# A change to a kernel

A Trainium2 kernel in raw Bass. Each change is traced through the code before it is run; then its result is given, and at the end why.

## The inputs

From the reference program:

~~~python
D_MODEL = 1024
BATCH = 1
SEQ = 512
DEPTH = 2
GRID_W = 64
CTX_LEN = 256
N_MIXERS = 2
RMS_EPS = 1e-6
RW_HEAD = 64
RW_WIDTH = D_MODEL
RW_HEADS = RW_WIDTH // RW_HEAD
W_LORA = 64
A_LORA = 64
RW_IN_COLS = 4 * RW_WIDTH + 2 * (W_LORA + A_LORA)
RW_MIX_COLS = 3 * RW_WIDTH + 2 * (W_LORA + A_LORA)
GN_EPS = 64e-5
DA_HEADS = 8
DA_HEAD = 64
DA_VHEAD = 2 * DA_HEAD
DA_QW = DA_HEADS * 2 * DA_HEAD
DA_VW = DA_HEADS * DA_VHEAD
DA_GW = DA_VW
DA_IN_COLS = 2 * DA_QW + DA_VW + DA_GW
SUBLN_EPS = 1e-5
ROPE_THETA = 10000.0
ROPE_FREQS = DA_HEAD // 4
Q_BLOCK = 128
N_A = (DEPTH + 1) // 2
N_B = DEPTH // 2
EPS = 1e-6
N_MOD = 9
GROUP_W = 256
MIX_W = 4 * GROUP_W
FNET_HEADS = 4
FNET_HD = GROUP_W // FNET_HEADS
MLA_HEADS = 4
QK_NOPE = 64
QK_ROPE = 32
AXIS_ROPE = QK_ROPE // 2
V_HD = 64
Q_RANK = 192
KV_RANK = 128
ROPE_BASE = 10000.0
SGU_HEADS = 4
SGU_HD = GROUP_W // SGU_HEADS
SGU_CHUNK = 128
POOL_WINDOWS = (2, 4, 8, 16)
POOL_GROUPS = len(POOL_WINDOWS)
D_FF = 2816
OFF_F = 0
def setup_inputs(seed=0):
    out = dict(first_inputs(seed))
    for name, value in second_inputs(seed + 1).items():
        if name != "x":
            out[name + "_2"] = value
    return out
def setup_inputs(seed=0):
    import zlib
    import numpy as np
    out = dict(_drawn_inputs(seed))
    spreads = {}
    factors = {'norm_g': 6.042,
     'rw_w2': 44.588,
     'rw_a0': 7.036,
     'rw_a2': 7.198,
     'rw_gn_g': 64.0,
     'rw_gn_b': 64.0,
     'da_qn': 42.377,
     'da_kn': 49.826,
     'da_lam': 8.0,
     'da_subln': 177.336,
     'ctx_2': 64.0,
     'c_ctx_2': 20.191,
     'g_ffn1_2': 21.368,
     'g_q_2': 200.0,
     'w_uq_2': 10.314,
     'g_kv_2': 200.0,
     'g_sgu_2': 29.208,
     'b_sgu_2': 200.0,
     's_pool_2': 22.52,
     'g_ffn2_2': 22.216,
     'rw_kk': 6.877,
     'b_ada_2': 8.0,
     'w13_ffn1_2': 4.157,
     'w2_ffn1_2': 4.194,
     'g_mix_2': 6.58,
     'w_in_2': 2.972,
     'w_fnet_2': 23.799,
     'w_ukv_2': 3.398,
     'w_sgu_2': 8.0,
     'w_pool_2': 8.0,
     'w_out_2': 2.939,
     'w13_ffn2_2': 4.161,
     'w2_ffn2_2': 4.17}
    for name, (base, spread) in spreads.items():
        noise = np.random.default_rng([zlib.crc32(name.encode()), seed]).standard_normal(out[name].shape)
        drawn = base * np.exp(spread * noise) if base else spread * noise
        out[name] = jnp.asarray(drawn.astype(out[name].dtype))
    for name, factor in factors.items():
        out[name] = (out[name] * factor).astype(out[name].dtype)
    return out
~~~

## The kernel

This version passes the check below. Parts that the changes do not touch are left out, as marked.

~~~python
import math
from contextlib import ExitStack
import concourse.bass as bass
import numpy as np
from concourse import mybir
from concourse.alu_op_type import AluOpType as ALU
F32 = mybir.dt.float32
F32R = mybir.dt.float32r
ACT = mybir.ActivationFunctionType
AX = mybir.AxisListType.X
P = 128
D = 1024
# ... lines 13 to 17 left out
CH = 64
NCH = T // CH
# ... lines 20 to 23 left out
FT = D_FF // P
# ... lines 25 to 30 left out
LATC = LAT // CH
# ... lines 32 to 35 left out
def constant_tables():
    t = {}
    row, col = np.arange(P)[:, None], np.arange(P)[None, :]
    t["ident"] = (row == col).astype(np.float32)
    t["head_ones"] = (row // HD == col // HD).astype(np.float32)
# ... lines 41 to 53 left out
def wkv_tables():
    t = {}
    row, col = np.arange(P)[:, None] % CH, np.arange(CH)[None, :]
    f = lambda ms: np.concatenate(ms, 1).astype(np.float32)
    def level(n):
        low = (row // (2 * n) == col // (2 * n)) & (row % (2 * n) >= n) & (col % (2 * n) < n)
        up = (col // (2 * n) == row // (2 * n)) & (col % (2 * n) >= n) & (row % (2 * n) < n)
        return up, low
    up1, low1 = level(1)
    t["mask_kb"] = f([col > row, col >= row, row > col, row >= col])
    t["mask_bb"] = -f([up1, col >= row, low1, row >= col])
    t["levels"] = f([m for n in INV_LEVELS for m in level(n)])
    t["eye"] = f([row == col])
    t["chunk_reset"] = np.tile((np.arange(T) % CH != 0).astype(np.float32), (P, 1))
# ... lines 68 to 89 left out
    for name, L in (("dft_lat", LAT), ("dft_ctx", CTX)):
# ... lines 91 to 93 left out
        both = np.stack([np.cos(a) * s, -np.sin(a) * s], 0).reshape(2, L // P, P, L)
# ... lines 95 to 97 left out
        for c0, L in BOTH:
# ... lines 99 to 104 left out
    out, at = {}, 0
# ... lines 106 to 121 left out
SIGNALS = (
    "ada_columns_taken", "ada_row_copied0", "ada_row_done0", "ada_tile_out0", "ada_transposed0", "ada_w_ready0",
    "ada_w_ready1", "am_done", "am_masked", "as_done", "as_ready", "attn_ready", "attn_t_ready", "attn_t_ready_act",
# ... lines 125 to 129 left out
    "lam_loaded", "lam_ready", "lam_row", "lam_sums", "latents_copied", "latents_done", "log_decay_ready",
# ... lines 131 to 142 left out
    "w_ready0", "w_ready1", "x_ready", "xz_done", "y2_done", "y2_ready", "y_done", "y_ready", "z_done", "z_masked",
)
SHARED = {
# ... lines 146 to 155 left out
    "half_gate_ready": "am_done",
# ... lines 157 to 162 left out
    "silu_a_ready0": "am_masked",
# ... lines 164 to 170 left out
    "w_hi_ready0": "as_done",
    "w_lo_ready0": "as_ready",
    "wkv_consts_loaded": "scores_done",
    "x_hi_ready": "block_ready",
    "x_lo_ready": "bonus_ready",
    "x_loaded": "ada_w_ready1",
# ... lines 177 to 182 stand in the diff
    "w_sums_made": "t_ready",
    "products_copied": "x_ready",
    "products_added": "u_copied",
}
# ... lines 187 to 190 left out
    def at(self, i, k):
        return self.per * i + (self.base + k)
# ... lines 193 to 195 left out
    def mark(self, ins, sig=None):
        sig = sig or self.own
        ins.then_inc(sig.h, 1)
        self.count[sig] = self.count.get(sig, 0) + 1
        return sig
    def __call__(self, ins, sig=None):
        sig = self.mark(ins, sig)
        self.eng.wait_ge(sig.h, sig.at(self.i, self.count[sig]))
    def end(self, before={}):
        for sig, n in self.count.items():
            n -= before.get(sig, 0)
            assert n == sig.per, f"{sig.name}: {n} a turn, stated {sig.per}"
class RowNorm:
    def __init__(self, K, C, at, buf):
        self.K, self.C, self.at, self.buf = K, C, at, [b[:, 0:C] for b in buf]
        sig = K.sig
# ... lines 212 to 228 left out
    def spread(self, pe):
        pe.wait_ge(self.acc_ready.h, self.acc_ready.at(0, KT - 1))
        mm, PS, at = self.K.nc.tensor.matmul, self.K.PS, self.at
# ... lines 232 to 235 left out
        for b in range(self.C // P):
            ins = mm(PS[:, at + b * P:at + b * P + P], self.rec[:, b:b + 1].broadcast_to([P, P]), self.K.const("ident"), start=True, stop=True)
# ... lines 238 to 242 left out
class Kernel:
    def __init__(self, nc, stack, dram):
# ... lines 245 to 256 left out
        self.PS = stack.enter_context(nc.psum_tensor("banks", [P, 8 * PSUM_BANK], F32))
# ... lines 258 to 279 left out
    def prefetch(self, sp, n, src):
        sp.dma_start(self.land[n], src).then_inc(self.sig(f"w_ready{n}", 16).h, 16)
    def sig(self, name, per=1):
        s = self.signals[name]
        s.per = per
        return s
# ... lines 286 to 292 left out
        at, n = self.const_at[name]
        return self.consts[:, at:at + n]
    def par(self, name):
        at, n = PARAM_AT[name]
# ... lines 297 to 300 left out
        out, at = [], 0
# ... lines 302 to 306 left out
    def opening(self):
# ... lines 308 to 324 left out
        bank = lambda b, n=512: PS[:, b * 512:b * 512 + n]
        row_bank, turn_bank, rstd_bank = bank(6, P), bank(7, P), 4
        mm, tt = nc.tensor.matmul, nc.vector.tensor_tensor
        sig = self.sig
# ... lines 329 to 362 left out
        with nc.Block() as block:
# ... lines 364 to 372 left out
            def _(pe):
# ... lines 374 to 394 left out
                for b in range(NB):
                    ins = mm(bank(rstd_bank, T)[:, b * P:b * P + P], rec[:, b:b + 1].broadcast_to([P, P]), ident, start=True, stop=True)
# ... lines 397 to 408 left out
            def _(act):
# ... lines 410 to 413 left out
                def take_rows(n):
# ... lines 415 to 417 left out
                    nc.scalar.copy(rows[:, n % 2], row_bank).then_inc(rows_copied.h, 1)
# ... lines 419 to 432 left out
                nc.scalar.copy(U[:, 1, 1:1 + LAT], bank(2))
                nc.scalar.copy(U[:, 1, LAT + 3:T + 3], bank(3, CTX))
            @block.vector
            def _(dve):
                L = Chain(dve, own)
                def add_bias(n):
                    dve.wait_ge(turned.h, turned.at(n, 1))
                    L(tt(mods[:, 4 * n:4 * n + 4], turn_bank.rearrange("p (j c) -> p j c", c=32)[:, :, 0:2],
                         bias[:, 4 * n:4 * n + 4].unsqueeze(2).broadcast_to([P, 4, 2]), ALU.add), added)
# ... lines 442 to 454 left out
                L(nc.vector.scalar_tensor_tensor(A, scale, 1.0, gain.unsqueeze(2).broadcast_to([P, KT, 2]), ALU.add, ALU.mult), gain_ready)
# ... lines 456 to 470 left out
    def linear(self, name, x, segs, gate, C_norm, norm_at, also):
        nc, PS, X = self.nc, self.PS, self.x3(self.X)
        C, G = segs[-1][0] + segs[-1][1], 4
# ... lines 474 to 479 left out
        src = self.dram[name]
        norm_buf = [self.arena[:, 20480 + T * n:20480 + T * n + T] for n in range(3)]
        norm = RowNorm(self, C_norm, norm_at, norm_buf)
        sig, mm = self.sig, nc.tensor.matmul
# ... lines 484 to 486 left out
        bank = lambda m, c0, n: PS[:, 2 * (m % 4) * 512 + c0:2 * (m % 4) * 512 + c0 + n]
        halves = lambda k: slice(2 * k, 2 * k + 2)
        with nc.Block() as block:
            @block.sync
            def _(sp):
                for dst, from_, ready in also["first"]:
                    sp.dma_start(dst, from_).then_inc(ready.h, 16)
                for g in range(2, G):
                    sp.wait_ge(w_lo.h, w_lo.at(0, 2 + g))
                    sp.dma_start(land[g], src[g]).then_inc(w_ready[g % 2].h, 16)
# ... lines 497 to 529 left out
            def _(act):
                def split(g):
# ... lines 532 to 534 left out
                    nc.scalar.copy(WH[:, g % 2], land[g]).then_inc(w_hi.h, 1)
# ... lines 536 to 539 left out
                for k in range(KT):
                    if k % 2 == 0:
                        nc.scalar.copy(WH[:, 0, halves(k // 2)], land[0][:, halves(k // 2)]).then_inc(w_hi.h, 1)
                    nc.scalar.copy(YH[:, k], x[:, k]).then_inc(y_hi.h, 1)
# ... lines 544 to 585 left out
    def ffn(self, layer, which, segs, m, gain, tag, following):
        nc, PS, X = self.nc, self.PS, self.x3(self.X)
        C = segs[-1][0] + segs[-1][1]
# ... lines 589 to 658 left out
        tt, stt, mm = nc.vector.tensor_tensor, nc.vector.scalar_tensor_tensor, nc.tensor.matmul
        bank = lambda b, n=H: PS[:, b * 512:b * 512 + n]
        spans = [(0, C)] if C <= 512 else [(0, H), (H, H)]
        sig = self.sig
# ... lines 663 to 676 left out
        def raw(q):
# ... lines 678 to 683 left out
        with nc.Block() as block:
            @block.sync
            def _(sp):
                for n, (kind, u, j) in list(enumerate(loads))[2:]:
                    sp.wait_ge(wlo.h, wlo.at(0, last_slot[n - 2] + 1))
                    if kind == "g":
                        src = self.dram[f"w13_{which}"][layer, u // (FT // 2), u % (FT // 2)].rearrange("p k n -> p (k n)")
                    else:
                        src = self.dram[f"w2_{which}"][layer, 2 * u + j]
                    sp.dma_start(land[n % 2], src).then_inc(w_ready[n % 2].h, 16)
                if following:
                    sp.wait_ge(wlo.h, wlo.at(0, Q))
                for n, src in enumerate(following):
                    self.prefetch(sp, n, src)
# ... lines 698 to 774 left out
            def _(act):
                def split(q):
# ... lines 777 to 784 left out
                    nc.scalar.copy(SH[:, q % RING], raw(q)).then_inc(whi.h, 1)
                def gate_half(u, h, src):
                    if u >= 2:
                        act.wait_ge(glo.h, glo.at(0, u - 1))
                    nc.scalar.activation(SG[u % 2][:, h * H:h * H + H], src, ACT.Silu).then_inc(sil_ready.h, 1)
                def g_high(u):
# ... lines 791 to 794 left out
                    nc.scalar.copy(GH[:, u % GR], SG[u % 2]).then_inc(ghi.h, 1)
                def x_sums(at):
                    act.wait_ge(sums_made.h, sums_made.at(0, at + 1))
                    if at < 4:
                        nc.scalar.copy(AH[:, S1:S4 + 1, at], X123).then_inc(sums_hi.h, 1)
                    else:
                        act.wait_ge(slot_done.h, slot_done.at(0, ended("g", PLAIN - 1, 3)))
                        nc.scalar.copy(AH[:, S3], F4[:, :, 0:H]).then_inc(sums_hi.h, 1)
                def copy_product(u, x):
                    nc.scalar.copy(x, bank(bank_no("g", u, 0))).then_inc(copied.h, 1)
# ... lines 805 to 844 left out
                for k in range(KT):
# ... lines 846 to 851 left out
                    nc.scalar.copy(pair_of(AH, k), halves(F[k])).then_inc(hi_ready.h, 1)
# ... lines 853 to 862 left out
            def _(dve):
                def split(q):
# ... lines 865 to 868 left out
                    tt(SL[:, q % RING], raw(q), SH[:, q % RING].bitcast(F32), ALU.subtract).then_inc(wlo.h, 1)
                    if not strassen or part not in (P1, P2, P5, P7):
                        return
                    b11, b21, _, b12, _, _, b22 = [raw(begin[kind, u] + x) for x in range(7)]
# ... lines 873 to 939 left out
                stt(A, scale, 1.0, gain.unsqueeze(2).broadcast_to([P, KT, 2]), ALU.add, ALU.mult).then_inc(gain_ready.h, 1)
# ... lines 941 to 1009 left out
    def rwkv(self):
# ... lines 1011 to 1014 left out
        mask_kb, mask_bb = self.const("mask_kb"), self.const("mask_bb").rearrange("p (x n) -> p x n", n=CH)
        levels = self.const("levels").rearrange("p (l n) -> p l n", n=2 * CH)
        two = lambda ap: ap.rearrange("p (d n) -> p d n", d=2)
        chunks = lambda ap: ap.rearrange("p (c n) -> p c n", n=CH)
# ... lines 1019 to 1022 left out
        KR = a[6].rearrange("p (w d n) -> p w d n", w=2, n=T)
        Kt, Rt, kb, bb = KR[:, 0], KR[:, 1], two(a[7]), two(a[8])
# ... lines 1025 to 1039 left out
        MK = [t.rearrange("p (b h d w n) -> p b h d w n", b=3, h=2, d=2, w=2) for t in (MK0, MK1)]
        XR = [t.rearrange("p (b d w h n) -> p b d w h n", b=3, d=2, w=2, h=2) for t in (XR0, XR1)]
# ... lines 1042 to 1051 left out
        bank = lambda b, n=512: PS[:, b * 512:b * 512 + n]
        banks2 = lambda b: PS[:, b * 512:b * 512 + 1024].rearrange("p (h n) -> p h n", n=512)
        half = lambda x: slice(HD * x, HD * x + HD)
        tok = lambda ch: slice(ch * CH, ch * CH + CH)
        bds = [(b, d) for b in range(3) for d in range(2)]
        tiles = [(x, y) for x in range(2) for y in range(2)]
        sig = self.sig
        w_ready, lw_ready, pads, more_ready = sig("pair_w_ready", 16), sig("lora_w_ready", 16), sig("pads_zeroed"), sig("pair_params_ready")
        proj_done, u_copied, gate_ready = sig("proj_done", 4), sig("u_copied", 3), sig("gate_silu_ready")
        lora_done, rates_ready, fac_ready = sig("lora_done", 4), sig("rates_ready", 4), sig("rate_gains_ready", 2)
        ls_ready, exp_ready = sig("log_decay_ready", 2), sig("exps_ready", 4)
        k_ready, r_ready, v_ready = sig("k_ready"), sig("r_ready"), sig("v_ready")
        ksq_ready, kss_done, kstd_ready = sig("k_square_ready"), sig("k_sum_done"), sig("k_norm_ready")
        krec_ready, kbc_done, kkn_ready = sig("k_rstd_ready"), sig("k_rstd_broadcast", 2), sig("k_normed")
# ... lines 1066 to 1071 stand in the diff
        hat_done, hat_ready = sig("hat_done", 4), sig("hat_ready", 4)
        g_done, g_ready = sig("g_done", 4), sig("g_ready", 2)
        y_done, y_ready, y2_done, y2_ready = sig("y_done", 4), sig("y_ready", 2), sig("y2_done", 4), sig("y2_ready", 2)
        mn_done, block_ready = sig("mn_done", 8), sig("block_ready", 2)
        o_done, o_copied, rt_ready, mk_summed = sig("o_done", 16), sig("o_copied", 2), sig("rt_ready", 2), sig("mk_summed", 2)
# ... lines 1077 to 1089 left out
        mods = self.mods[:, 32:96].rearrange("p (t c) -> p t c", c=2)
        U_in, tmp_in = self.carve(rest, [3 * 772, 772])
        U_in = U_in.rearrange("p (j n) -> p j n", n=772)
        X3 = self.x3(self.X)
# ... lines 1094 to 1100 stand in the diff
        lora_bank = lambda i, q: (2, 4, 2 if i else 0, 4 if i else 2)[q]
        with nc.Block() as block:
            @block.sync
            def _(sp):
# ... lines 1105 to 1113 left out
                for n in range(ADA):
# ... lines 1115 to 1118 left out
                    src = self.dram["ada_w0"][4 + n] if n < 2 else self.dram["ada_w1"][n - 2]
                    sp.dma_start(ada_w[n % 2], src).then_inc(ada_ready[n % 2].h, 16)
# ... lines 1121 to 1124 left out
            @block.gpsimd
            def _(pool):
                zero = lambda n: eps[:, 4:5].unsqueeze(2).broadcast_to([P, 3, n])
                for pad in (U[:, :, 0:1], U[:, :, LAT + 1:LAT + 3], U[:, :, T + 3:T + 4]):
# ... lines 1129 to 1136 stand in the diff
            def _(pe):
                def project(i, j):
                    b, col = proj_bank[j], columns_of[j]
                    for c0, n in BOTH:
                        for kt in range(KT):
                            ins = mm(PS[:, b * 512 + c0:b * 512 + c0 + n], Wp[:, kt, col * P:col * P + P], HN[:, kt, c0:c0 + n],
# ... lines 1143 to 1154 left out
                def head_sum(b, src, done):
                    for c0, n in BOTH:
                        ins = mm(PS[:, b * 512 + c0:b * 512 + c0 + n], blk, src[:, c0:c0 + n], start=True, stop=True)
# ... lines 1158 to 1160 left out
                def head_stats(b, src, done):
                    for n in range(NB):
                        ins = mm(bank(b)[:, 2 * n:2 * n + 2], src[:, n * P:n * P + P], blk[:, 0:P:HD], start=True, stop=True)
                    ins.then_inc(done.h, 1)
                    yield 1.3
                def broadcast(b, stat, done):
                    for n in range(NB):
                        for h in range(2):
                            ins = mm(PS[half(h), b * 512 + n * P:b * 512 + n * P + P], stat[:, 2 * n + h:2 * n + h + 1].broadcast_to([P, HD]),
# ... lines 1170 to 1173 left out
                def beside_scan(i, nxt, gn):
# ... lines 1175 to 1224 left out
                    pe.wait_ge(bsq_ready.h, bsq_ready.at(nxt, 1))
                    yield from head_sum(6, bp, bsum_done)
# ... lines 1227 to 1244 left out
                def beside_last_scan(i):
# ... lines 1246 to 1256 left out
                    yield from tile_turn(1)
                    pe.wait_ge(orec_ready.h, orec_ready.at(i - 1, 1))
                    yield from broadcast(2, orec, obc_done)
                    for n in range(2, 5):
# ... lines 1261 to 1269 stand in the diff
                                     src[half(h), d, t], KR[half(h), :, d, t], start=True, stop=True)
                            if q == 3:
                                ins.then_inc(am_done.h, 1)
                def inverse_seed(i, e):
                    for n, (b, d) in enumerate(bds):
                        for h, c in tiles:
                            t = tok(2 * (3 * e + b) + c)
                            ins = mm(bank(4 * e + 2 + h)[half(c), n * CH:n * CH + CH], Kt[half(h), d, t], bb[half(h), d, t],
                                     start=True, stop=True)
                            if n == 5:
                                ins.then_inc(as_done.h, 1)
                def level_z(i, e):
                    for n, (b, d) in enumerate(bds):
                        for c, h in tiles:
                            ins = mm(bank(4 * e + c)[half(h), n * CH:n * CH + CH], As[e][half(c), h, b, d], XR[e][half(c), b, d, 0, h],
                                     start=True, stop=True)
                            if n == 5:
                                ins.then_inc(z_done.h, 1)
                def level_t(i, e):
                    for n, (b, d) in enumerate(bds):
                        ins = nc.tensor.transpose(bank(4 * e + 2, 768)[:, n * P:n * P + P],
                                                  XR[e][:, b, d, 0].rearrange("p h n -> p (h n)"), ident)
                    ins.then_inc(t_done.h, 1)
                def level_xz(i, e):
                    for n, (b, d) in enumerate(bds):
                        for h, c in tiles:
                            ins = mm(bank(4 * e + h)[half(c), n * CH:n * CH + CH], Ts[e][half(h), b, d, c], Zs[e][half(h), c, b, d],
                                     start=True, stop=True)
                            if n == 5:
                                ins.then_inc(xz_done.h, 1)
                def time_major(i, e, b):
                    sl = slice((3 * e + b) * P, (3 * e + b + 1) * P)
                    for n, src in enumerate((Kt[:, 0, sl], Kt[:, 1, sl], v[:, sl])):
                        ins = nc.tensor.transpose(bank(4 * e + 2)[:, n * P:n * P + P], src, ident)
                    ins.then_inc(tr_done.h, 1)
                def time_major_hats(i, e, bs, bnk):
                    for m, b in enumerate(bs):
                        sl = slice((3 * e + b) * P, (3 * e + b + 1) * P)
                        for n, src in enumerate((kb[:, 0, sl], kb[:, 1, sl], bb[:, 0, sl], bb[:, 1, sl])):
                            ins = nc.tensor.transpose(bank(bnk + m)[:, n * P:n * P + P], src, ident)
                    ins.then_inc(hat_done.h, 1)
                def g_products(i, e):
                    for n, (b, d, h) in enumerate((b, d, h) for b, d in bds for h in range(2)):
                        for c in range(2):
                            ins = mm(bank(4 * e + 2, 768)[half(c), n * CH:n * CH + CH], MK[e][half(c), b, h, d, 0], Vt[e][half(c), b, h],
# ... lines 1315 to 1317 left out
                def y_products(i, e, bs, done):
                    ns = [(b, d, h) for b in bs for d in range(2) for h in range(2)]
                    for b, d, h in ns:
                        n = 4 * b + 2 * d + h
                        for c in range(2):
                            ins = mm(bank(4 * e, 1536)[half(c), n * P:n * P + P], XR[e][half(c), b, d, 0, h],
# ... lines 1324 to 1326 left out
                def transitions(i, e):
                    for n, (b, d) in enumerate(bds):
                        for c, h in tiles:
                            mm(bank(4 * e + c)[half(h), n * CH:n * CH + CH], GK[e][half(c), b, d, h, 1], kbb[e][half(c), b, 2 + d, h],
                               start=True, stop=True)
                        for c, h in tiles:
                            mm(bank(4 * e + 2 + c)[half(h), n * CH:n * CH + CH], kbb[e][half(c), b, d, h], Vt[e][half(c), b, h],
                               start=True, stop=False)
                        for c, h in tiles:
                            ins = mm(bank(4 * e + 2 + c)[half(h), n * CH:n * CH + CH], kbb[e][half(c), b, 2 + d, h],
# ... lines 1337 to 1339 left out
                def outputs(i):
                    for e in range(2):
# ... lines 1342 to 1345 left out
                        for b in range(3):
                            for c, h in tiles:
                                mm(bank(2 + c)[half(h), b * CH:b * CH + CH], Vt[e][half(c), b, h], MK[e][half(c), b, h, 0, 1],
                                   start=True, stop=False)
                            for d in range(2):
                                for c, h in tiles:
                                    ins = mm(bank(2 + c)[half(h), b * CH:b * CH + CH], GK[e][half(c), b, d, h, 0], XR[e][half(c), b, d, 1, h],
# ... lines 1353 to 1356 left out
                        for n, (b, d) in enumerate(bds):
                            for c, h in tiles:
                                ins = mm(bank(4 + c)[half(h), n * CH:n * CH + CH], GK[e][half(c), b, d, h, 1], XR[e][half(c), b, d, 1, h],
                                         start=True, stop=True)
                                if n == 5:
                                    ins.then_inc(o_done.h, 1)
                            yield 0.12
                def blocks_of(i):
                    pe.wait_ge(streams.h, streams.at(i, 1))
# ... lines 1366 to 1376 stand in the diff
                            if l == 0:
                                pe.wait_ge(as_ready.h, as_ready.at(i, e + 1))
                            pe.wait_ge(x_ready.h, x_ready.at(i, 2 * l + e + 1))
                            level_z(i, e)
# ... lines 1381 to 1385 left out
                        for e in range(2):
                            pe.wait_ge(z_masked.h, z_masked.at(i, 2 * l + e + 1))
                            pe.wait_ge(t_ready.h, t_ready.at(i, 2 * l + e + 1))
                            level_xz(i, e)
# ... lines 1390 to 1395 stand in the diff
                    for e in range(2):
                        pe.wait_ge(x_ready.h, x_ready.at(i, 10 + e + 1))
                        y_products(i, e, (0, 1), y_done)
                    for e in range(2):
# ... lines 1400 to 1407 left out
                def scan_of(i, fill):
                    pe.wait_ge(block_ready.h, block_ready.at(i, 2))
                    owed = 0
                    for n, (s, d) in enumerate(steps):
# ... lines 1412 to 1414 left out
                        for h in range(2):
                            mm(bank(d)[half(h), 0:CH], Mst[half(h), to % 2, to // 2, d], Nall[half(h), before % 2, before // 2, d],
# ... lines 1417 to 1421 left out
                    for c in range(NCH):
                        ds_ = [d for d in range(2) if ORDER[d][0] != c]
                        for d in ds_:
                            before = ORDER[d][ORDER[d].index(c) - 1]
                            for h in range(2):
                                ins = mm(PS[half(h), CH * c:CH * c + CH], Nall[half(h), before % 2, before // 2, d], Rt[half(h), d, tok(c)],
# ... lines 1428 to 1453 left out
            def _(act):
                def take_rows(n):
# ... lines 1456 to 1458 left out
                    nc.scalar.copy(rows[:, n % 2], bank(6, P)).then_inc(rows_copied.h, 1)
                def take_columns(n):
                    act.wait_ge(turned.h, turned.at(n, 1))
                    nc.scalar.copy(mods[:, 4 * n:4 * n + 4], bank(7, P).rearrange("p (j c) -> p j c", c=32)[:, :, 0:2]).then_inc(cols_taken.h, 1)
# ... lines 1463 to 1473 left out
                def streams_of(i, gn):
# ... lines 1475 to 1495 left out
                    nc.scalar.activation(kstd, bank(6, 12), ACT.Sqrt, bias=eps[:, 3:4]).then_inc(kstd_ready.h, 1)
                    take_projection(i, V_)
                    act.wait_ge(proj_done.h, proj_done.at(i, 4))
                    if gn is not None:
# ... lines 1500 to 1505 stand in the diff
                    for l in range(5):
                        for e in range(2):
                            act.wait_ge(t_done.h, t_done.at(i, 2 * l + e + 1))
                            nc.scalar.copy(Ts[e].rearrange("p b d c n -> p (b d c n)"), bank(4 * e + 2, 768)).then_inc(t_ready.h, 1)
                        for e in range(2):
                            if l <= 2:
                                act.wait_ge(tr_done.h, tr_done.at(i, 2 * l + e + 1))
                                nc.scalar.copy(GK[e][:, l, :, :, 1].rearrange("p d h n -> p (d h) n"),
                                               bank(4 * e + 2, 2 * P).rearrange("p (x n) -> p x n", n=HD))
                                nc.scalar.copy(Vt[e][:, l].rearrange("p h n -> p (h n)"), bank(4 * e + 2)[:, 2 * P:3 * P]).then_inc(tm_ready.h, 1)
                            if l == 3:
                                act.wait_ge(g_done.h, g_done.at(i, 2 * e + 2))
                                nc.scalar.copy(GK[e][:, :, :, :, 0].rearrange("p b d h n -> p (b d h) n"),
                                               bank(4 * e + 2, 768).rearrange("p (x n) -> p x n", n=HD)).then_inc(g_ready.h, 1)
                    def take_hats(e, b, n, bnk, m):
                        src, dst = banks2(bnk) if n == 2 else bank(bnk).unsqueeze(1), kbb[e][:, b:b + n]
                        act.wait_ge(hat_done.h, hat_done.at(i, m))
                        act.wait_ge(xz_done.h, xz_done.at(i, 32 + 4 * e + 4))
                        nc.scalar.copy(dst[:, :, 0:2].rearrange("p b x h n -> p b (x h n)"), src[:, :, 0:2 * P])
                        nc.scalar.mul(dst[:, :, 2:4].rearrange("p b x h n -> p b (x h n)"), src[:, :, 2 * P:4 * P], -1.0).then_inc(hat_ready.h, 1)
                    for e in range(2):
                        take_hats(e, 0, 2, 4 * e + 2, e + 1)
                    for e in range(2):
                        act.wait_ge(y_done.h, y_done.at(i, 2 * e + 2))
                        nc.scalar.copy(GK[e][:, 0:2].rearrange("p b d h x n -> p (b d h x n)"), bank(4 * e, 1024)).then_inc(y_ready.h, 1)
                        take_hats(e, 2, 1, 4 * e + 3, 2 + e + 1)
                    for e in range(2):
                        act.wait_ge(o_done.h, o_done.at(i, 8 * e + 4))
                        nc.scalar.copy(Y[:, i, 3 * e * P:3 * (e + 1) * P].rearrange("p (b c n) -> p c b n", c=2, n=CH),
                                       banks2(2)[:, :, 0:192].rearrange("p c (b n) -> p c b n", n=CH)).then_inc(o_copied.h, 1)
# ... lines 1536 to 1559 left out
            def _(dve):
# ... lines 1561 to 1589 left out
                def receptance_terms(i, e, L):
                    dve.wait_ge(o_done.h, o_done.at(i, 8 * e + 8))
                    for c in range(2):
                        Rc = Rt[:, :, 3 * e * P:3 * (e + 1) * P].rearrange("p d (b c n) -> p c b d n", c=2, n=CH)[:, c]
                        L.mark(tt(Rc, Rc, banks2(4)[:, c, 0:384].rearrange("p (b d n) -> p b d n", b=3, d=2), ALU.add),
                               rt_ready if c else None)
                def beside_scan(nxt, gn, L):
# ... lines 1597 to 1630 left out
                    L(stt(bp, bp, pair[:, nxt, RKW:RKW + 1], r, ALU.mult, ALU.mult), bsq_ready)
# ... lines 1632 to 1637 left out
                    L.mark(tt(kb[:, 0], fac[:, 0], E3[:, 0], ALU.mult))
                    L.mark(tt(kb[:, 1], fac[:, 1], E3[:, 1], ALU.mult))
# ... lines 1640 to 1650 left out
                    L.mark(tt(bb[:, 0], aD[:, 0], kkn, ALU.mult))
                    yield 40
                    L(tt(bb[:, 1], aD[:, 1], kkn, ALU.mult))
                    L.mark(tt(bb[:, 0], bb[:, 0], E3[:, 0], ALU.mult))
                    yield 42
                    L.mark(tt(bb[:, 1], bb[:, 1], E3[:, 1], ALU.mult))
                    yield 44
                    dve.wait_ge(bsum_done.h, bsum_done.at(nxt, 1))
                    L(tt(bon[nxt % 2], bank(6, T), v, ALU.mult), streams)
# ... lines 1660 to 1674 left out
                    for d in range(2):
                        L.mark(tt(chunks(Rt[:, d]), chunks(r), with_own[d], ALU.mult))
                def blocks_of(i, L):
                    heads = lambda m: m.unsqueeze(1).broadcast_to([P, 2, *m.shape[1:]])
# ... lines 1679 to 1687 stand in the diff
                                L.mark(tt(X_, X_, eye.unsqueeze(1).unsqueeze(1).broadcast_to([P, 6, 2, CH]), ALU.add), x_ready)
                    for l in range(5):
                        for e in range(2):
                            dve.wait_ge(z_done.h, z_done.at(i, 4 * (2 * l + e) + 4))
                            L.mark(tt(Zs[e].rearrange("p c b d n -> p c b (d n)"), banks2(4 * e)[:, :, 0:384].rearrange("p c (b n) -> p c b n", b=3),
                                      levels[:, l].unsqueeze(1).unsqueeze(1).broadcast_to([P, 2, 3, 2 * CH]), ALU.mult), z_masked)
                        for e in range(2):
                            dve.wait_ge(xz_done.h, xz_done.at(i, 4 * (2 * l + e) + 4))
                            X_ = XR[e].rearrange("p b d w h n -> p h (b d) w n")[:, :, :, 0]
                            L.mark(tt(X_, X_, banks2(4 * e)[:, :, 0:384].rearrange("p h (x n) -> p h x n", n=CH), ALU.subtract), x_ready)
# ... lines 1698 to 1700 left out
                    for e in range(2):
                        dve.wait_ge(mn_done.h, mn_done.at(i, 4 * e + 4))
                        part = lambda t: t[:, :, 3 * e:3 * e + 3].rearrange("p c b d n -> p c (b d) n")
                        of = lambda b: banks2(b)[:, :, 0:384].rearrange("p c (x n) -> p c x n", n=CH)
                        L.mark(tt(part(Mst), of(4 * e), eye.unsqueeze(1).unsqueeze(1).broadcast_to([P, 2, 6, CH]), ALU.add))
                        ep = EPc[i % 2][:, :, 3 * e:3 * e + 3].rearrange("p c b d -> p c (b d)").unsqueeze(3).broadcast_to([P, 2, 6, CH])
                        L.mark(tt(part(Nall), of(4 * e + 2), ep, ALU.mult), block_ready)
                def scan_of(i, fill, L):
                    due = next(fill)
                    for n, (s, d) in enumerate(steps):
                        dve.wait_ge(scan_done.h, scan_done.at(i, 2 * n + 2))
                        c, b = ORDER[d][s] % 2, ORDER[d][s] // 2
                        L.mark(stt(Nall[:, c, b, d], bank(d)[:, 0:CH], EPc[i % 2][:, c, b, d:d + 1], Nall[:, c, b, d], ALU.mult, ALU.add), state_ready)
# ... lines 1714 to 1738 left out
                L(tt(mods, mods, self.par("ada_b")[:, 16:48].unsqueeze(2).broadcast_to([P, 4 * ADA, 2]), ALU.add), ada_added)
                self.advance(L.count[own], own)
        self.advance(1, pads, more_ready, shifted_in, tanh_ready, ada_added, back)
        self.advance(ADA // 2, *ada_ready)
# ... lines 1743 to 1749 stand in the diff
    def diff_attention(self, gain, shift, scale_by):
        nc, PS = self.nc, self.PS
        HN = self.x3(self.HN)
        blk, ones, ident, eps = (self.const(n) for n in ("head_ones", "ones", "ident", "eps"))
# ... lines 1754 to 1757 left out
        Yf, rope, QKf, raw, sq, VGf, Pf, attn, AT, O, On, junk, lams, ada_w, rows = self.carve(
# ... lines 1759 to 1763 left out
        raw, sq = part(raw), part(sq)
# ... lines 1765 to 1769 left out
        AT = AT.rearrange("p (s t n) -> p s t n", s=2, n=P)
# ... lines 1771 to 1777 left out
        bank = lambda b, n=512: PS[:, b * 512:b * 512 + n]
# ... lines 1779 to 1785 left out
        mm, tt, stt = nc.tensor.matmul, nc.vector.tensor_tensor, nc.vector.scalar_tensor_tensor
        sig = self.sig
        gain_ready, hat_ready, hn_ready = sig("da_gain_ready"), sig("da_hat_ready"), sig("da_normed_ready")
        lam_loaded, lam_sums, lam_exps, lam_row, lam_bc = sig("lam_loaded", 32), sig("lam_sums"), sig("lam_exps"), sig("lam_row"), sig("lam_broadcast")
# ... lines 1790 to 1804 left out
        at, n_rope = self.phase_at["rope_da"]
        with nc.Block() as block:
# ... lines 1807 to 1830 left out
            def _(pe):
# ... lines 1832 to 1866 left out
                def broadcast(b, n_blocks, first):
                    for t in range(n_blocks):
                        for c in range(2):
                            col = first + 2 * t + c
                            ins = mm(bank(b, T)[half(c), t * P:t * P + P], rec[:, col:col + 1].broadcast_to([P, HD]), ident, start=True, stop=True)
# ... lines 1872 to 1928 left out
                pe.wait_ge(lam_row.h, lam_row.at(0, 1))
# ... lines 1930 to 1985 left out
            def _(act):
                def take_rows(n):
# ... lines 1988 to 1990 left out
                    nc.scalar.copy(rows[:, n % 2], ada_bank).then_inc(rows_copied.h, 1)
                def take_columns(n):
                    act.wait_ge(turned.h, turned.at(n, 1))
                    nc.scalar.copy(mods2[:, 4 * n:4 * n + 4], ada_bank.rearrange("p (j c) -> p j c", c=32)[:, :, 0:2]).then_inc(cols_taken.h, 1)
                def take_k(i):
                    act.wait_ge(k_done.h, k_done.at(i, 1))
                    nc.scalar.activation(sq[1], bank(6, T), ACT.Square)
                    nc.scalar.copy(raw[1], bank(6, T)).then_inc(k_copied.h, 1)
                def take_q(i):
                    act.wait_ge(q_done.h, q_done.at(i, 1))
                    nc.scalar.activation(sq[0], bank(6), ACT.Square)
                    nc.scalar.copy(raw[0], bank(6)).then_inc(q_copied.h, 1)
# ... lines 2003 to 2005 left out
                def take_vg(i, t):
# ... lines 2007 to 2010 left out
                    nc.scalar.copy(VG[i % 2][:, o:o + n], bank(6 + t % 2)[:, 0:n]).then_inc(vg_copied.h, 1)
# ... lines 2012 to 2024 left out
                def take_attn(i, q):
# ... lines 2026 to 2032 left out
                    nc.scalar.copy(AT[:, q % 2].rearrange("p t n -> p (t n)"), bank(4, T)).then_inc(at_ready.h, 1)
# ... lines 2034 to 2056 left out
                act.wait_ge(lam_sums.h, lam_sums.at(0, 1))
# ... lines 2058 to 2111 left out
            def _(dve):
# ... lines 2113 to 2115 left out
                def norm_and_rope(i, L):
# ... lines 2117 to 2119 left out
                    for j, (g, b, n) in enumerate((("da_qn", 0, LAT), ("da_kn", 2, T))):
                        L(stt(QK[i % 2][j], raw[j], self.par(g), bank(b, n), ALU.mult, ALU.mult), qk_normed)
# ... lines 2122 to 2152 left out
                stt(A, scale_by, 1.0, gain.unsqueeze(2).broadcast_to([P, KT, 2]), ALU.add, ALU.mult).then_inc(gain_ready.h, 1)
# ... lines 2154 to 2227 left out
    def mixing(self, layer, last, gain, shift, scale, gate, following):
        nc, PS = self.nc, self.PS
        segs = LATENT if last else BOTH
        C = segs[-1][0] + segs[-1][1]
        nb, S = C // P, len(segs)
# ... lines 2233 to 2275 left out
        bank = lambda b, n=512: PS[:, b * 512:b * 512 + n]
        half = lambda c: slice(HD * c, HD * c + HD)
        qs = lambda qt: slice(qt * P, qt * P + P)
        mm, tt, stt = nc.tensor.matmul, nc.vector.tensor_tensor, nc.vector.scalar_tensor_tensor
# ... lines 2280 to 2294 left out
        sig = self.sig
# ... lines 2296 to 2318 left out
        with nc.Block() as block:
# ... lines 2320 to 2547 left out
            def _(act):
                def split(s):
# ... lines 2550 to 2557 left out
                    nc.scalar.copy(split_tile(s)[0], raw_tile(s)).then_inc(w_hi.h, 1)
# ... lines 2559 to 2593 left out
                nc.scalar.copy(Z[:, 2, 0:C], bank(0, C)).then_inc(z_a.h, 1)
                nc.scalar.copy(Z[:, 3], bank(2, T)).then_inc(z_a.h, 1)
# ... lines 2596 to 2604 left out
                def take_head(i):
                    b = 2 * (i % 3)
                    act.wait_ge(head_done.h, head_done.at(0, i + 1))
                    dst, src = (QH[0:96, i, 0:C], PS[0:96, b * 512:b * 512 + C]) if i < 4 else (KH[0:64, i - 4], PS[0:64, b * 512:b * 512 + T])
                    nc.scalar.copy(dst, src).then_inc(head_out.h, 1)
# ... lines 2610 to 2614 left out
                for t in range(NB):
                    act.wait_ge(v_done.h, v_done.at(0, t + 1))
                    nc.scalar.copy(Vt[:, t], bank(4 + t % 2, 256)).then_inc(v_out.h, 1)
                take_all(prep[4])
                for p in range(len(pairs)):
# ... lines 2620 to 2629 left out
                    nc.scalar.copy(AT[:, 0, ks], bank(0, T)[:, ks]).then_inc(at_a.h, 1)
# ... lines 2631 to 2634 left out
                for at, k in enumerate(out_order):
                    if k == 2:
                        act.wait_ge(o_out.h, o_out.at(0, len(pairs)))
                    nc.scalar.copy(ZH[:, k, 0:C], Z[:, OUT[k], 0:C]).then_inc(z_hi.h, 1)
# ... lines 2639 to 2788 left out
def build(nc, dram):
    with ExitStack() as stack:
        K = Kernel(nc, stack, dram)
        mods = K.mods[:, :].rearrange("p (t c) -> p t c", c=2)
        with ExitStack() as scope:
# ... lines 2794 to 2799 left out
            heads = [(K.ring[:, 4096 * i:4096 * i + 4096].rearrange("p (k n) -> p k n", n=512), dram["da_head"][i], K.sig(f"da_w_ready{i}", 16))
# ... lines 2801 to 2824 left out
def packed(i):
# ... lines 2826 to 2834 left out
    C = D
# ... lines 2836 to 2859 left out
    for src, dst in ((a["w_fnet_2"], fn), (a["w_pool_2"], pool)):
# ... lines 2861 to 2893 left out
def kernel(**inputs):
# ... lines 2895 to 2898 left out
    dram = {n: nc.dram_tensor(f"in_{n}", v.shape, F32, kind="ExternalInput").ap() for n, v in arrays.items()}
    dram["out"] = nc.dram_tensor("out_t", (P, KT, LAT), F32, kind="ExternalOutput").ap()
# ... lines 2901 to 2904 left out
~~~

## The check

Each version is built for the chip and then run in the instruction-level simulator with its race detector on. The run must end, and the outputs must be finite and agree with the reference within bounds. A version can fail by a data race, a semaphore race, a deadlock, NaN or inf, wrong values, a read of memory that it has not written, or a refusal by the build. The simulator fills memory that was never written with NaN and refuses most reads of bytes that still belong to an earlier tile.

## Change 1, to the kernel above

~~~diff
--- before.py
+++ after.py
@@ -177,6 +177,8 @@
     "da_gain_ready": "hat_done",
     "da_hat_ready": "y_done",
     "da_normed_ready": "y2_done",
+    "mk_copied": "lam_sums",
+    "mk_masked": "lam_row",
     "x_sums_made": "streams_ready",
     "x_sums_hi": "state_ready",
     "x_sums_lo": "scan_done",
@@ -1066,6 +1068,7 @@
         bsq_ready, bsum_done, streams = sig("bonus_ready"), sig("bonus_sum_done"), sig("streams_ready")
         am_done, am_masked = sig("am_done", 24), sig("am_masked", 6)
         as_done, as_ready = sig("as_done", 8), sig("as_ready", 2)
+        mk_copied, mk_masked = sig("mk_copied", 6), sig("mk_masked", 6)
         x_ready, z_done, z_masked, xz_done = sig("x_ready", 12), sig("z_done", 40), sig("z_masked", 10), sig("xz_done", 40)
         t_done, t_ready = sig("t_done", 10), sig("t_ready", 10)
         tr_done, tm_ready = sig("tr_done", 6), sig("tm_ready", 6)
@@ -1094,7 +1097,6 @@
         own = sig("dve_order")
         mm, tt, stt = nc.tensor.matmul, nc.vector.tensor_tensor, nc.vector.scalar_tensor_tensor
         steps = [(s, d) for s in range(1, NCH) for d in range(2)]
-        am_bank = lambda e, j: 4 * e + (0, 2, 0)[j]
         K_, R_, V_, G_ = range(4)
         columns_of = {K_: 1, R_: 0, V_: 2, G_: 3}
         proj_bank = {K_: 6, R_: 4, V_: 6, G_: 4}
@@ -1129,8 +1131,13 @@
                     ins = nc.gpsimd.tensor_tensor(pad, zero(pad.shape[2]), zero(pad.shape[2]), ALU.add)
                 ins.then_inc(pads.h, 1)
                 for i in range(PAIRS):
+                    for j in range(3):
+                        for e in range(2):
+                            raw = MK[e][:, j].rearrange("p h d w n -> p h (d w n)")
+                            pool.wait_ge(mk_copied.h, mk_copied.at(i, 2 * j + e + 1))
+                            nc.gpsimd.tensor_tensor(raw, raw, mask_kb.unsqueeze(1).broadcast_to([P, 2, 256]), ALU.mult).then_inc(mk_masked.h, 1)
                     for e in range(2):
-                        pool.wait_ge(am_masked.h, am_masked.at(i, 5 + e))
+                        pool.wait_ge(mk_masked.h, mk_masked.at(i, 5 + e))
                         both = MK[e][:, :, :, 0, 1], MK[e][:, :, :, 1, 1]
                         nc.gpsimd.tensor_tensor(both[0], both[0], both[1], ALU.add).then_inc(mk_summed.h, 1)
             @block.tensor
@@ -1261,9 +1268,8 @@
                         yield from tile_rows(n)
                         yield from tile_turn(n)
                 def first_products(i, e, j):
-                    ba = am_bank(e, j)
                     for q in range(4):
-                        d, src, col = q % 2, (kb, bb)[q // 2], 128 * q
+                        d, src, ba, col = q % 2, (kb, bb)[q // 2], 4 * e + 2 * (q // 2), 128 * (q % 2)
                         for h, c in tiles:
                             t = tok(2 * (3 * e + j) + c)
                             ins = mm(bank(ba + h)[half(c), col:col + 2 * CH].rearrange("p (w n) -> p w n", w=2),
@@ -1366,11 +1372,12 @@
                     pe.wait_ge(gate_ready.h, gate_ready.at(i, 1))
                     for j in range(3):
                         for e in range(2):
-                            if j == 2:
-                                pe.wait_ge(am_masked.h, am_masked.at(i, e + 1))
+                            if j:
+                                pe.wait_ge(am_masked.h, am_masked.at(i, 2 * (j - 1) + e + 1))
+                                pe.wait_ge(mk_copied.h, mk_copied.at(i, 2 * (j - 1) + e + 1))
                             first_products(i, e, j)
                     for e in range(2):
-                        pe.wait_ge(am_masked.h, am_masked.at(i, 2 + e + 1))
+                        pe.wait_ge(am_masked.h, am_masked.at(i, 4 + e + 1))
                         inverse_seed(i, e)
                     for l in range(5):
                         for e in range(2):
@@ -1390,6 +1397,7 @@
                             if l <= 2:
                                 time_major(i, e, l)
                             if l == 3:
+                                pe.wait_ge(mk_masked.h, mk_masked.at(i, 5 + e))
                                 g_products(i, e)
                             if l == 4:
                                 time_major_hats(i, e, (0, 1), 4 * e + 2)
@@ -1500,6 +1508,10 @@
                         act.wait_ge(pair_done.h, pair_done.at(gn, 1))
                     nc.scalar.activation(Gs[i % 2], bank(4, T), ACT.Silu).then_inc(gate_ready.h, 1)
                 def blocks_of(i):
+                    for j in range(3):
+                        for e in range(2):
+                            act.wait_ge(am_done.h, am_done.at(i, 4 * (2 * j + e) + 4))
+                            nc.scalar.copy(MK[e][:, j].rearrange("p h d w n -> p h (d w n)"), banks2(4 * e)[:, :, 0:256]).then_inc(mk_copied.h, 1)
                     for e in range(2):
                         act.wait_ge(as_done.h, as_done.at(i, 4 * e + 4))
                         nc.scalar.copy(As[e].rearrange("p h b d n -> p h (b d n)"), banks2(4 * e + 2)[:, :, 0:384]).then_inc(as_ready.h, 1)
@@ -1679,9 +1691,8 @@
                     for j in range(3):
                         for e in range(2):
                             dve.wait_ge(am_done.h, am_done.at(i, 4 * (2 * j + e) + 4))
-                            src = banks2(am_bank(e, j))
-                            L.mark(tt(MK[e][:, j].rearrange("p h d w n -> p h (d w n)"), src[:, :, 0:256], heads(mask_kb), ALU.mult))
-                            L(tt(XR[e][:, j].rearrange("p d w h n -> p h (d w) n"), src[:, :, 256:512].rearrange("p h (x n) -> p h x n", n=CH),
+                            src = banks2(4 * e + 2)
+                            L(tt(XR[e][:, j].rearrange("p d w h n -> p h (d w) n"), src[:, :, 0:256].rearrange("p h (x n) -> p h x n", n=CH),
                                  heads(mask_bb), ALU.mult), am_masked)
                             if j == 2:
                                 X_ = XR[e].rearrange("p b d w h n -> p (b d) w h n")[:, :, 0]
@@ -1743,7 +1754,7 @@
         self.advance(ADA, rows_done, rows_copied, turned, cols_taken)
         self.advance(PAIRS, w_ready, lw_ready, proj_done, u_copied, gate_ready, lora_done, rates_ready, fac_ready, ls_ready,
                      exp_ready, k_ready, r_ready, v_ready, ksq_ready, kss_done, kstd_ready, krec_ready, kbc_done, kkn_ready,
-                     bsq_ready, bsum_done, streams, am_done, am_masked, as_done, as_ready, x_ready, z_done, z_masked, xz_done,
+                     bsq_ready, bsum_done, streams, am_done, am_masked, mk_copied, mk_masked, as_done, as_ready, x_ready, z_done, z_masked, xz_done,
                      t_done, t_ready, tr_done, tm_ready, hat_done, hat_ready, g_done, g_ready, y_done, y_ready, y2_done,
                      y2_ready, mn_done, block_ready, o_done, o_copied, rt_ready, mk_summed, scan_done, state_ready, oscan_done, o_ready,
                      osum_done, o_centred, osq_ready, ovar_done, ostd_ready, orec_ready, obc_done, o_scaled, pair_done)
~~~

### Trace

1. The diff, hunk by hunk.
 - SHARED: `mk_copied` takes the semaphore of `lam_sums`, and `mk_masked` that of `lam_row`.
 - Signals: both stated as 6 per pair.
 - `am_bank` is removed.
 - Pool: six in-place multiplies of `MK[e][:, j]` by `mask_kb` per pair, and the sum's wait moves from `am_masked` to `mk_masked`.
 - PE `first_products`: kb products go to banks 4e, 4e+1 and bb products to 4e+2, 4e+3, columns 0:256. The waits before j = 1, 2, before `inverse_seed` and before `g_products` change.
 - ACT: six copies of banks 4e, 4e+1 into MK.
 - DVE: the MK multiply is gone; XR is read from banks 4e+2, 4e+3.
 - `advance`: the two names are added.

2. Addresses of the products. With q = 0, 1 the source is kb, `ba` = 4e, and col = 0, 128, where d = q % 2. Each matmul writes `(p (w n))`, 128 columns, so bank 4e+h holds (d, w, n) in 0:256. ACT copies `banks2(4 * e)[:, :, 0:256]`, shape [P, 2, 256] with h outer, to `MK[e][:, j]` as h (d w n). MK is laid out `b h d w n`, so those orders agree. With q = 2, 3, `ba` = 4e+2 and col = 0, 128 again. DVE reads `banks2(4 * e + 2)[:, :, 0:256]` as [P, 2, 4, 64] into `p h (d w) n`, with `heads(mask_bb)` of the same shape. e = 1 gives banks 4, 5 and 6, 7. No column is past a bank.

3. Mask order. `mask_kb` is four 64-column blocks: col > row, col >= row, row > col, row >= col. That is (d0,w0), (d0,w1), (d1,w0), (d1,w1), and `unsqueeze(1).broadcast_to([P, 2, 256])` repeats it over h. The same factors as before reach the same elements, each exactly once per turn: a copy followed by one multiply by 0 or 1.

4. Legality. Could Pool be touching PSUM? `raw` and `mask_kb` are MK and `consts`. The old Pool sum already operates on MK, and the Trainium skill's PSUM page bars Pool only from PSUM. ACT is the reader of PSUM here, in fp32, across two banks, the same shape class as the `As[e]` copy from `banks2(4 * e + 2)`. The allocation of MK itself is in left-out lines.

5. Counts of `am_done`. The increment falls at q == 3 for each of four tiles, so (j,e) = (0,0) ends at 4, (0,1) at 8, (1,0) at 12, (2,1) at 24. ACT and DVE both wait for `4 * (2 * j + e) + 4`: 4, 8, 12, up to 24. The kb matmuls q = 0, 1 precede q = 3 on PE, and the TensorE page states that MATMULs complete in program order, so ACT's source is complete.

6. Bank reuse inside the block. For j = 1, e = 0 PE waits for `am_masked` 1 and `mk_copied` 1: both readers of banks 0 to 3 from (0,0) have finished. For j = 1, e = 1 the values are 2; for j = 2 they are 3 and 4. DVE increments in j, e order and so does ACT, so the values name the right turns. While ACT reads 4e, 4e+1, DVE reads 4e+2, 4e+3 and PE is at most in the other e. No two engines share a bank.

7. What about j = 0, which now writes 4e+2, 4e+3 as well? In the old code j = 1 wrote those banks, and its only condition was `if j == 2`. So both sets followed the same two waits, `streams` and `gate_ready`, with none in between. The order against earlier readers is the old one.

8. After the products. `inverse_seed` writes 4e+2+h and waits for `am_masked` 5+e, the (2,e) read of those banks; ACT has no read there at that point. Then `level_z` writes 4e+c, which ACT's (2,e) copy reads, and no `mk_copied` 5 or 6 wait is printed on PE. The question is whether that is open. At l = 0 PE waits for `as_ready` e+1. ACT issues all six MK copies before the As copies, and the skill's PSUM page calls ScalarE a strict FIFO queue. The As[0] copy also waits for `as_done`, and its completion stands behind the six copies. `level_z` cannot start before `as_ready`, so the read is over.

9. Pool order. `mk_copied` waits are 1 to 6 in j, e order; `mk_masked` rises 1 to 6. The sum for e = 0 waits for 5, which is (2,0), after (0,0) at 1 and (1,0) at 3. The sum for e = 1 waits for 6. For Pool after Pool in SBUF, each partition here reads itself, and the `mk_masked` wait stands between the multiplies and the sum.

10. Readers of MK. `g_products` at l = 3 reads w = 0 after `mk_masked` 5+e, so all three j of that e are masked. The sum modifies only d = 0, w = 1, disjoint from w = 0. `outputs` reads `MK[..., 0, 1]`; its waits are in left-out lines, but the diff leaves them and `mk_summed` still follows masking. `y_products` runs later on PE, after value 6.

11. Next pair. ACT overwrites MK at pair i+1 after `am_done.at(i+1, 4)`. PE issued those matmuls after the `outputs(i)` reads, and those follow Pool's sums. Thus ACT's write is behind Pool's reads of pair i. For scratch sharing MK's bytes, any DVE use before `streams` is ordered through PE; the carve is left out.

12. Does Pool see `mask_kb` loaded? It reads after `mk_copied` 1, behind `am_done`, behind `streams`. DVE needs `chunk_reset`, from the same `wkv_tables`, for the decay work ahead of `streams`. The load's waits are left out, so this closes only as far as the tables arrive together.

13. Cycles. Pair 0: PE posts (0,0) and (0,1) freely, ACT and DVE answer 1 and 2, and PE proceeds to j = 1. ACT reaches the copies after `gate_ready`, which PE already needs. Pool needs only ACT. PE's wait at l = 3 needs Pool's six multiplies, whose inputs are long done. No loop closes. Pair 7 repeats it with bases 42 to 48.

14. DVE chain. The removed `L.mark` lowered only the `own` count, which `self.advance(L.count[own], own)` takes from the actual count. The XR write still increments and waits through `am_masked`; for j == 2 the eye add reads settled data.

15. Shared semaphores. `self.advance(PAIRS, ...)` includes both names, so bases move by 6 × PAIRS, and `lam_sums.at(0, 1)` in `diff_attention` starts above them, in a later Block. Whether another rwkv name already sits on these two is in left-out SHARED lines; no printed line shows it.

16. Weighing. Banks, masks, counts and reuse waits all agree. The riskiest access is ACT's read of banks 4e, 4e+1 at j = 2 against `level_z`, closed by `pe.wait_ge(as_ready.h, as_ready.at(i, e + 1))` behind ACT's FIFO. What remains is the unseen alias table, the carve and the constants' load. The forecast is a pass.

Verdict before the run: it passes the check (chance of passing: 84 in 100).

### Result

The version passed the check. It also gave the right result on a Trainium2 chip.

## Why change 1 passed

A near version failed with a data race:

~~~text
PsumBankConflict: PSUM bank conflict (core 0): Activation READ(banks) and the earlier DVE READ(banks) both use PSUM bank 0, partitions 0-31, and nothing orders them: the earlier instruction is DVE instruction #82 and engine Activation is only synchronized with DVE instructions through #81.
Prior Instruction I-13273 : DVE TensorTensor wait:S[am_done]>=5 out=[dt.float32@arena_first_set+19968:[[25216, 128], [64, 2], [128, 4], [1, 64]]] in=[dt.float32@banks_set+256:[[4096, 128], [512, 2], [1, 256]], dt.float32@wkv_consts_set+256:[[1984, 128], [0, 2], [1, 256]]] op=AluOpType.mult  update:S[am_masked]++1
[cut]
~~~

From that version to this one:

~~~diff
--- before.py
+++ after.py
@@ -1098,5 +1098,4 @@
         mm, tt, stt = nc.tensor.matmul, nc.vector.tensor_tensor, nc.vector.scalar_tensor_tensor
         steps = [(s, d) for s in range(1, NCH) for d in range(2)]
-        am_bank = lambda e, j: 4 * e + (0, 2, 0)[j]
         K_, R_, V_, G_ = range(4)
         columns_of = {K_: 1, R_: 0, V_: 2, G_: 3}
@@ -1270,7 +1269,6 @@
                         yield from tile_turn(n)
                 def first_products(i, e, j):
-                    ba = am_bank(e, j)
                     for q in range(4):
-                        d, src, col = q % 2, (kb, bb)[q // 2], 128 * q
+                        d, src, ba, col = q % 2, (kb, bb)[q // 2], 4 * e + 2 * (q // 2), 128 * (q % 2)
                         for h, c in tiles:
                             t = tok(2 * (3 * e + j) + c)
@@ -1375,11 +1373,10 @@
                     for j in range(3):
                         for e in range(2):
-                            if j == 2:
-                                pe.wait_ge(am_masked.h, am_masked.at(i, e + 1))
-                                pe.wait_ge(mk_copied.h, mk_copied.at(i, e + 1))
+                            if j:
+                                pe.wait_ge(am_masked.h, am_masked.at(i, 2 * (j - 1) + e + 1))
+                                pe.wait_ge(mk_copied.h, mk_copied.at(i, 2 * (j - 1) + e + 1))
                             first_products(i, e, j)
                     for e in range(2):
-                        pe.wait_ge(am_masked.h, am_masked.at(i, 2 + e + 1))
-                        pe.wait_ge(mk_copied.h, mk_copied.at(i, 2 + e + 1))
+                        pe.wait_ge(am_masked.h, am_masked.at(i, 4 + e + 1))
                         inverse_seed(i, e)
                     for l in range(5):
@@ -1515,5 +1512,5 @@
                         for e in range(2):
                             act.wait_ge(am_done.h, am_done.at(i, 4 * (2 * j + e) + 4))
-                            nc.scalar.copy(MK[e][:, j].rearrange("p h d w n -> p h (d w n)"), banks2(am_bank(e, j))[:, :, 0:256]).then_inc(mk_copied.h, 1)
+                            nc.scalar.copy(MK[e][:, j].rearrange("p h d w n -> p h (d w n)"), banks2(4 * e)[:, :, 0:256]).then_inc(mk_copied.h, 1)
                     for e in range(2):
                         act.wait_ge(as_done.h, as_done.at(i, 4 * e + 4))
@@ -1695,6 +1692,6 @@
                         for e in range(2):
                             dve.wait_ge(am_done.h, am_done.at(i, 4 * (2 * j + e) + 4))
-                            src = banks2(am_bank(e, j))
-                            L(tt(XR[e][:, j].rearrange("p d w h n -> p h (d w) n"), src[:, :, 256:512].rearrange("p h (x n) -> p h x n", n=CH),
+                            src = banks2(4 * e + 2)
+                            L(tt(XR[e][:, j].rearrange("p d w h n -> p h (d w) n"), src[:, :, 0:256].rearrange("p h (x n) -> p h x n", n=CH),
                                  heads(mask_bb), ALU.mult), am_masked)
                             if j == 2:
~~~

Splitting the old DVE read between ACT and DVE was the dangerous part: both start on the same `am_done` value with no order between them.

This version keeps them apart in `first_products`: `ba` is `4 * e + 2 * (q // 2)`. The kb products land in banks 4e and 4e+1, read by ACT through `banks2(4 * e)`. The bb products land in 4e+2 and 4e+3, read by DVE through `banks2(4 * e + 2)`. Each j now fills all four banks of its e, so PE waits for `am_masked` and `mk_copied` whenever `if j:` holds. `level_z`, which writes 4e+c, stands behind `as_ready`, whose copy follows the MK copies on ACT.

The near version left both halves in `am_bank(e, j)`: ACT copied columns 0:256 while DVE multiplied 256:512 of the same banks. The message names that pair: an Activation READ against a DVE TensorTensor reading `banks_set+256`, `[512, 2]`, `[1, 256]`, conflicting in bank 0. Disjoint columns do not help.

The rule comes from the message and from the Trainium skill's PSUM page: two engines on one bank and quadrant collide, reads against reads included. By that page the near version would also raise `PSUM_COLLISION` on a chip wherever the reads overlap; not run.

The trace in hindsight. Step 6 decided it: "ACT reads 4e, 4e+1, DVE reads 4e+2, 4e+3", with its waits 1, 2, 3, 4 recounted correctly. Step 8 closed the remaining ACT read.

One false number: step 13 says "bases 42 to 48". The offset of pair 7 is 6 × 7 = 42, and its values above the name's start are 43 to 48; the finding is untouched.

Steps 11, 12 and 15 rested partly on left-out lines. The pass shows no fault from the carve, the constants' load or the alias table in the simulator; the chip run gave the right result. Step 12 gains support from the message: the mask operand, at offset 256, lies in `wkv_consts_set`, whose row length 1984 is the sum of the five tables of `wkv_tables` (256 + 256 + 640 + 64 + 768). Step 4 named `consts` as the tensor of `mask_kb`; the message points to this separate tensor instead, and the finding stands, since the mask is still not in PSUM.

To carry over. When a PSUM result read by one engine is split between ScalarE and VectorE, check that the two reads fall in different banks or quadrants or are ordered by a wait; disjoint columns of one bank and quadrant still conflict.
